# A change to a kernel

A Trainium2 kernel in raw Bass. Each change is traced through the code before it is run; then its result is given, and at the end why.

## The inputs

From the reference program:

~~~python
D_MODEL = 1024
BATCH = 1
SEQ = 128
DEPTH = 2
DEC_BATCH = 1
DEC_SEQ = 128
PAST_LEN = 128
GRID_W = 64
N_EVEN = (DEPTH + 1) // 2
N_ODD = DEPTH // 2
A_W = D_MODEL // 2
DH_A = 64
H_A = A_W // DH_A
NA_KH = 8
NA_KW = 16
QCB = 16
KCB = 32
NCB = GRID_W // QCB
B_W = D_MODEL // 2
DK = 128
DV = 128
H_B = B_W // DK
CONV_K = 3
CHUNK = 64
MIX_W = A_W + B_W
IN_COLS = 3 * A_W + 4 * B_W + 4 * H_B
POOL_WINDOWS = (2, 4, 8, 16)
POOL_G = D_MODEL // len(POOL_WINDOWS)
D_FF = 7 * D_MODEL // 2
N_EXP = 8
TOP_K = 2
EPS = 1e-6
NEG_INF = -1e30
kernel_name = 'hybrid_diffusion_prefix_step'
_drawn_inputs = setup_inputs
def setup_inputs(seed: int = 0) -> dict:
    key = jax.random.key(seed)
    keys = iter(jax.random.split(key, 40))
    def nrm(shape, scale):
        return jax.random.normal(next(keys), shape, jnp.float32) * scale
    d = D_MODEL
    dt = jnp.exp(jax.random.uniform(next(keys), (N_EVEN, 2, H_B), jnp.float32, math.log(1e-3), math.log(1e-1)))
    a_log = jnp.log(jax.random.uniform(next(keys), (N_EVEN, 2, H_B), jnp.float32, 1.0, 16.0))
    return {
        'x_prompt': nrm((BATCH, SEQ, d), 1.0),
        'x_sample': nrm((DEC_BATCH, DEC_SEQ, d), 1.0),
        'cache_k_ctx': nrm((DEC_BATCH, N_EVEN, PAST_LEN, H_A, DH_A), 1.0),
        'cache_v_ctx': nrm((DEC_BATCH, N_EVEN, PAST_LEN, H_A, DH_A), 1.0),
        'state_delta': nrm((DEC_BATCH, N_EVEN, 2, H_B, DK, DV), 0.1),
        'c': nrm((DEC_BATCH, d), 1.0),
        'c_ctx': nrm((d,), 1.0),
        'w_mod': nrm((DEPTH, d, 6 * d), 0.5 * d ** -0.5),
        'b_mod': nrm((DEPTH, 6 * d), 0.02),
        'norm_g': 1.0 + nrm((DEPTH, 2, d), 0.1),
        'final_g': 1.0 + nrm((d,), 0.1),
        'w_in': nrm((N_EVEN, d, IN_COLS), d ** -0.5),
        'conv_w': nrm((N_EVEN, CONV_K, 3 * B_W), CONV_K ** -0.5),
        'a_log': a_log,
        'dt_bias': dt + jnp.log(-jnp.expm1(-dt)),
        'rpb': nrm((N_EVEN, H_A, 2 * NA_KH - 1, 2 * NA_KW - 1), 0.1),
        'o_gain': 1.0 + nrm((N_EVEN, DV), 0.1),
        'w_out': nrm((N_EVEN, MIX_W, d), MIX_W ** -0.5),
        'ffn_gate': nrm((N_EVEN, d, D_FF), d ** -0.5),
        'ffn_up': nrm((N_EVEN, d, D_FF), d ** -0.5),
        'ffn_down': nrm((N_EVEN, D_FF, d), D_FF ** -0.5),
        'pool_w': nrm((N_ODD, len(POOL_WINDOWS), POOL_G, POOL_G), POOL_G ** -0.5),
        'pool_scale': 1.0 + nrm((N_ODD, d), 0.1),
        'w_router': nrm((N_ODD, d, N_EXP), d ** -0.5),
        'moe_gate': nrm((N_ODD, N_EXP, d, D_FF), d ** -0.5),
        'moe_up': nrm((N_ODD, N_EXP, d, D_FF), d ** -0.5),
        'moe_down': nrm((N_ODD, N_EXP, D_FF, d), D_FF ** -0.5),
    }
def setup_inputs(seed=0):
    import zlib
    import numpy as np
    out = dict(_drawn_inputs(seed))
    spreads = {}
    factors = {'rpb': 32.299, 'o_gain': 3.639, 'cache_k_ctx': 3.035}
    for name, (base, spread) in spreads.items():
        noise = np.random.default_rng([zlib.crc32(name.encode()), seed]).standard_normal(out[name].shape)
        drawn = base * np.exp(spread * noise) if base else spread * noise
        out[name] = __import__('jax').numpy.asarray(drawn.astype(out[name].dtype))
    for name, factor in factors.items():
        out[name] = (out[name] * factor).astype(out[name].dtype)
    return out
~~~

## The kernel

This version passes the check below. Parts that the changes do not touch are left out, as marked.

~~~python
from contextlib import ExitStack
import concourse.bass as bass
from concourse import mybir
F32 = mybir.dt.float32
R32 = mybir.dt.float32r
I32 = mybir.dt.int32
U32 = mybir.dt.uint32
BF16 = mybir.dt.bfloat16
ALU = mybir.AluOpType
ACT = mybir.ActivationFunctionType
AX = mybir.AxisListType
P = 128
D = 1024
KT = D // P
NB = 2
H_A, DH_A, A_W = 8, 64, 512
H_B, DK, B_W = 4, 128, 512
GRID_W = 64
# ... lines 19 to 23 left out
N_EXP = 8
# ... lines 25 to 28 left out
RAW = 6
SPLIT = 3
LEVELS = 7
MOD_FIRST = 4
MOD_WIN = 6
MOD_FFN = MOD_FIRST + MOD_WIN
WIN = 2 * MOD_FIRST
WOUT = WIN + 14 + 2 * MOD_WIN
FFN = WOUT + 4
FFN_CHUNK = 6 + 4
MOE = FFN + 4 + 4 + FFN_CHUNK * (NC - 1) + 2
UNROLL = 3
UNITS_E = 6 * NC
assert MOD_FFN + 2 * NC == 24 and (NC - 1) % UNROLL == 0
assert FFN_CHUNK * UNROLL % RAW == 0 and MOE % RAW == 0 and UNITS_E % RAW == 0
WIN_ORDER = (("b", 3), ("b", 4), ("b", 5), ("aq", 0), ("ak", 1), ("av", 2), ("z", 6))
SEMS = """LT_saved L_beta L_masked L_turned ab_saved ab_turned acc_added acc_zeroed act_step attnT_saved
attn_masked attn_turned band_ready band_scaled beta_ready bias_loaded bias_masked cache_loaded
cols_saved consts_ready conv_done conv_mid conv_sum counts_turned csil_ready csplit_ready ct_ready
decay_ready diag_ready diff_ready dve_step egc_ready finalg_loaded g_ready gates_saved gates_turned
# ... lines 49 to 55 stand in the diff
silu_ready silu_z small_loaded soft_in softplus_l sq_ready ss_turned st_ready state_saved
state_stored state_turned std_ready sumsq_ready tri_ready v_turned var_ready vnew_saved vnew_turned
weights_used x1_tmp x_loaded x_updated xg_hi xg_lo xn_ready xn_turned xx_saved xx_turned yT_hi
yT_lo y_hi y_lo y_ready y_stored y_turned yb_ready yp_ready yss_ready ystd_ready z_gained zr_ready""".split()
def win_unit(i, h=0):
# ... lines 61 to 63 left out
def ffn_unit(u):
    return FFN + 8 + FFN_CHUNK * u
def rep(ap, axis, n):
    shape = list(ap.shape)
    shape.insert(axis, n)
    return ap.unsqueeze(axis).broadcast_to(shape)
def build(nc, x_prompt, x_sample, cache_k, cache_v, state0, c, c_ctx, w_mod, b_mod, norm_g, final_g,
# ... lines 71 to 74 left out
    with top:
# ... lines 76 to 78 left out
        raw_full = [top.enter_context(nc.semaphore(f"raw_full{i}")) for i in range(RAW)]
        ps = top.enter_context(nc.psum_tensor("ps", [P, 8, 512], F32))
# ... lines 81 to 84 left out
        ident = sbuf(top, "ident", [P])
        ones = sbuf(top, "ones", [P])
        eps = sbuf(top, "eps", [1])
# ... lines 88 to 105 left out
        tri = sbuf(mixer, "tri", [4, P])
        lev = sbuf(mixer, "lev", [LEVELS, 2, P], BF16)
        b_ch = sbuf(mixer, "b_ch", [12, 256])
        R = sbuf(mixer, "R", [16, P])
# ... lines 110 to 114 left out
        bias = sbuf(mixer, "bias", [H_A, P])
# ... lines 116 to 122 left out
        sm = sbuf(mixer, "sm", [24, 16])
# ... lines 124 to 135 left out
        T = [sbuf(work, f"T{i}", [16, P]) for i in range(7)]
        work.close()
        decay, attn, LT, CTa, X, XT, M1 = T
# ... lines 139 to 175 left out
        finalg = diag[:, 0:2].rearrange("p a k n -> p (a k n)")
# ... lines 177 to 179 left out
        def load(sp, n, k, src, first=False):
            if not first:
                sp.wait_ge(s["lo_ready"], n - RAW + 1)
            sp.dma_start(raw[:, k % RAW], src).then_inc(raw_full[k % RAW], 16)
        def split_hi(act, n, k, turn):
            act.wait_ge(raw_full[k % RAW], 16 * turn)
            act.wait_ge(s["weights_used"], n + 1)
            nc.scalar.activation(w_hi[:, k % SPLIT], raw[:, k % RAW], ACT.Copy).then_inc(s["hi_ready"], 1)
        def split_lo(dve, n, k):
            dve.wait_ge(s["hi_ready"], n + 1)
            nc.vector.tensor_tensor(w_lo[:, k % SPLIT], raw[:, k % RAW], w_hi[:, k % SPLIT].bitcast(F32),
                                    ALU.subtract).then_inc(s["lo_ready"], 1)
# ... lines 192 to 195 left out
        def multiply(pe, n, k, xh, xl, kt0, banks, start, stop):
            pe.wait_ge(s["lo_ready"], n + 1)
            for i, (b, bank) in enumerate(banks):
                cut = slice(b * P, b * P + P)
# ... lines 200 to 277 left out
        def _(pool):
            steps = [0]
            def step(ins):
                steps[0] += 1
                ins.then_inc(s["pool_step"], 1)
                pool.wait_ge(s["pool_step"], steps[0])
# ... lines 284 to 290 left out
            nc.gpsimd.tensor_tensor(fold[:, :], ident[:, 0:2], ident[:, 2:4], ALU.add).then_inc(s["consts_ready"], 1)
# ... lines 292 to 296 left out
            pool.sem_inc(s["tri_ready"], 1)
            step(nc.gpsimd.memset(rev[:, :], 0.0))
            for r in range(NROW):
                cut = slice(r * GRID_W, (r + 1) * GRID_W)
                keep(rev[cut, cut], [[1, GRID_W]], 1 - GRID_W, 1, fill=1.0, op=ALU.not_equal)
            step(nc.gpsimd.memset(lev[:, :, :, :], 0.0))
            for l in range(LEVELS):
                h = 1 << l
                v = lev[:, l].rearrange("p d (b r) -> p d b r", r=2 * h)
# ... lines 306 to 313 left out
            for r in range(NROW):
                v = bias[r * GRID_W:(r + 1) * GRID_W].rearrange("p h (r c) -> p (h r) c", r=NROW)
# ... lines 316 to 319 left out
            pool.wait_ge(s["g_ready"], 1)
            pool.wait_ge(s["mod_cols_saved"], MOD_FFN)
            nc.gpsimd.tensor_copy(attn[:, :, :], rep(sm[:, 8], 2, P)).then_inc(s["grep_ready"], 1)
# ... lines 323 to 350 stand in the diff
                    nc.gpsimd.tensor_tensor(ct[:, 8 * b:8 * b + 8].rearrange("p (d h) n -> p d h n", d=2),
                                            LT[:, 8 * b:8 * b + 8].rearrange("p (d h) n -> p d h n", d=2),
                                            rep(lev[:, l], 2, H_B), ALU.mult).then_inc(s["ct_ready"], 1)
            pool.wait_ge(s["m1_turned"], 20)
            pool.wait_ge(s["kdf_ready"], 1)
            pool.wait_ge(s["ktok_saved"], 1)
            for d in range(2):
                nc.gpsimd.tensor_tensor(CTa[:, 4 * d:4 * d + 4], b_ch[:, 8:10].rearrange("p a (c n) -> p (a c) n", n=P),
                                        rep(sm[:, 13, 4 * d:4 * d + 4], 2, P), ALU.mult).then_inc(s["kd_ready"], 1)
# ... lines 360 to 362 left out
            def gates(i):
                pool.wait_ge(s["mod_cols_saved"], (MOD_FFN, MOD_FFN + 1, MOD_FFN + NC, MOD_FFN + NC)[i])
                if i == 2:
                    pool.wait_ge(s["pgate_ready"], 1)
                gate = pgate if i == 2 else mcol[:, i // 2, 24 * (i % 2) + 16:24 * (i % 2) + 24]
                if i:
                    pool.wait_ge(s["gates_turned"], i)
                for b in range(NB):
                    for h in range(2):
                        nc.gpsimd.tensor_tensor(diag[:, 2 * b + h], rep(ident[:, :], 1, 4),
                                                rep(gate[:, 4 * h:4 * h + 4, b], 2, P), ALU.mult)\
                            .then_inc(s["diag_ready"], 1)
# ... lines 375 to 393 left out
        def _(act):
            steps = [0]
            def step(ins):
                steps[0] += 1
                ins.then_inc(s["act_step"], 1)
                act.wait_ge(s["act_step"], steps[0])
            def fetch(dst, src, name):
                act.dma_start(dst, src).then_inc(s[name], 16)
# ... lines 402 to 419 left out
            def copy_row(n, m, j, bank):
                act.wait_ge(s["weights_used"], used(n))
                nc.scalar.activation(m[0:4, j], ps[0:4, bank, :], ACT.Copy).then_inc(s["mod_rows_copied"], 1)
            def norm(i):
# ... lines 424 to 432 left out
                nc.scalar.activation(std[:, :], var[:, :], ACT.Sqrt).then_inc(s["std_ready"], 1)
            def modulate(m, i, hTf, hTh=None):
                for b in range(NB):
                    act.wait_ge(s["xn_turned"], 2 * m + b + 1)
                    for t in range(4, KT):
                        last = nc.scalar.activation(hTf[:, t, b * P:b * P + P], ps[:, 4 + 2 * b + t // 4, (t % 4) * P:(t % 4 + 1) * P],
                                                    ACT.Identity, scale=scp[:, i, t, b:b + 1],
                                                    bias=mcol[:, i // 2, 24 * (i % 2) + t, b:b + 1])
# ... lines 441 to 456 left out
            def copy_proj(i):
# ... lines 458 to 468 left out
                nc.scalar.activation(out, src, ACT.Copy, scale=scale).then_inc(s["proj_saved"], 1)
# ... lines 470 to 487 left out
            nc.scalar.activation(sm[:, 4], sm[:, 3], ACT.Ln, bias=1.0).then_inc(s["softplus_l"], 1)
            def conv_tmp(t):
                return (LT if t < 8 else CTa)[:, 2 * (t % 8):2 * (t % 8) + 2]
            act.wait_ge(s["mod_cols_saved"], MOD_FFN)
# ... lines 492 to 495 left out
            nc.scalar.activation(kcT[:, :, :], ps[:, 4].rearrange("p (a n) -> p a n", n=P), ACT.Copy).then_inc(s["k_saved"], 1)
            nc.scalar.activation(kc[:, :], ps[:, 5], ACT.Copy).then_inc(s["k_saved"], 1)
# ... lines 498 to 500 left out
            for j in range(3):
                act.wait_ge(s["conv_sum"], 12 + 4 * j + 4)
                nc.scalar.activation(b_ch[:, 4 * j:4 * j + 4], (LT[:, 8 * j:8 * j + 8] if j < 2 else CTa[:, 0:8])
# ... lines 504 to 507 left out
            nc.scalar.activation(R.rearrange("p (a c) n -> p a (c n)", c=2), b_ch[:, 0:8], ACT.Square).then_inc(s["sq_ready"], 1)
            act.wait_ge(s["gc_saved"], 1)
            nc.scalar.activation(sm[:, 12], sm[:, 10], ACT.Exp).then_inc(s["egc_ready"], 1)
# ... lines 511 to 516 stand in the diff
            for b in range(NB):
                act.wait_ge(s["diff_ready"], b + 1)
                nc.scalar.activation(decay[:, 8 * b:8 * b + 8], decay[:, 8 * b:8 * b + 8], ACT.Exp, scale=-1.0)\
                    .then_inc(s["decay_ready"], 1)
            for i in range(3):
# ... lines 522 to 536 stand in the diff
                    nc.scalar.activation(M1[:, 4 * g:4 * g + 4].rearrange("p a n -> p (a n)"), ps[:, g], ACT.Copy)\
                        .then_inc(s["m1_saved"], 1)
            for g in range(4):
                act.wait_ge(s["vnew_turned"], g + 1)
                nc.scalar.activation(M1[:, 4 * g:4 * g + 4].rearrange("p a n -> p (a n)"), ps[:, g], ACT.Copy)\
                    .then_inc(s["vnew_saved"], 1)
            act.wait_ge(s["o_b_turned"], 2)
            nc.scalar.activation(y[:, 0, 512:1024], ps[:, 4], ACT.Copy).then_inc(s["ob0_ready"], 1)
            act.wait_ge(s["state_turned"], 1)
            nc.scalar.activation(CTa[:, 8:16].rearrange("p (a c) n -> p a (c n)", c=4), ps[:, 0:2, :], ACT.Copy)\
# ... lines 547 to 550 left out
            nc.scalar.activation(sm[:, 16, 0:8], sm[:, 15, 0:8], ACT.Sqrt).then_inc(s["ystd_ready"], 1)
            def save_gate(i):
                act.wait_ge(s["gates_turned"], i + 1)
                if i:
                    act.wait_ge(s["x_updated"], i)
                nc.scalar.activation(gate_bc.rearrange("p b (h n) -> p (b h) n", n=512), ps[:, 0:4, :], ACT.Copy)\
                    .then_inc(s["gates_saved"], 1)
            act.wait_ge(s["y_turned"], 2)
            act.wait_ge(s["state_stored"], 48)
# ... lines 560 to 566 stand in the diff
            modulate(1, 1, hTf1, hTh1)
            def ffn_split(n, k, turn, count):
                for i in range(count):
                    split_hi(act, n + i, k + i, turn + (k + i) // RAW + 1)
# ... lines 571 to 574 left out
            def ffn_boundary(n, k, turn, c):
                ffn_split(n, k, turn, 3)
                for b in range(NB):
                    act.wait_ge(s["h_turned"], NB * c + b + 1)
                    nc.scalar.activation(hcTh[:, :, b * P:b * P + P], ps[:, 2 * b, :].rearrange("p (t n) -> p t n", n=P),
# ... lines 580 to 586 stand in the diff
                for u in range(UNROLL):
                    k = ffn_unit(u)
                    n = k + FFN_CHUNK * UNROLL * r
                    turn = FFN_CHUNK * UNROLL // RAW * r
                    ffn_split(n, k, turn, 2)
                    copy_row(n - 1, m41, 1, 1)
                    ffn_split(n + 2, k + 2, turn, 2)
                    ffn_silu(n + 1)
                    ffn_split(n + 4, k + 4, turn, 2)
                    ffn_boundary(n + 6, k + 6, turn, UNROLL * r + u + 1)
            ffn_split(MOE - 2, MOE - 2, 0, 2)
            copy_row(MOE - 3, m41, 1, 1)
            save_gate(1)
            norm(2)
            fetch(poolw[:, :, :], pool_w[0].rearrange("g (t p) n -> p (g t) n", p=P), "poolw_loaded")
            save_gate(2)
# ... lines 603 to 609 stand in the diff
                nc.scalar.activation(htok_h[:, b], ps[:, 4 + 2 * b:6 + 2 * b, :], ACT.Copy).then_inc(s["htok_hi"], 1)
            act.wait_ge(s["route_dd"], 1)
            nc.scalar.activation(rt[:, 5, :, 1:2], rt[:, 5, :, 0:1], ACT.Exp).then_inc(s["route_exp"], 1)
            def save_gathered(q, cnt):
                act.wait_ge(s["gathered_hi"], cnt)
                nc.scalar.activation(hTh1[:, :, q * P:q * P + P].rearrange("p (a c) n -> p a c n", c=4),
                                     ps[:, 6:8, :].rearrange("p a (c n) -> p a c n", n=P), ACT.Copy).then_inc(s["xg_hi"], 1)
            def save_result(n_last):
                act.wait_ge(s["weights_used"], used(n_last))
                nc.scalar.activation(yh.rearrange("p (a n) -> p a n", n=512), ps[:, 2:4, :], ACT.Copy).then_inc(s["y_hi"], 1)
            def expert(n0, turn0, hbase, q, j):
                def save_hidden(cnt):
                    act.wait_ge(s["h_turned"], cnt + 1)
                    nc.scalar.activation(hcTh[:, :, 0:P], ps[:, 4, :].rearrange("p (t n) -> p t n", n=P), ACT.Copy)\
# ... lines 624 to 627 left out
                def chunk(cc, peeled):
                    m = n0 + 6 * cc - 2
                    for k in range(6):
# ... lines 631 to 634 left out
                        split_hi(act, m + k, 4 + k, turn0 + cc + (4 + k) // RAW)
                        if k == 3:
                            gate_silu(m + 1)
                for k in range(4):
                    split_hi(act, n0 + k, k, turn0 + 1)
# ... lines 640 to 645 left out
                    chunk(cc, 0)
                split_hi(act, n0 + UNITS_E - 2, 4, turn0 + NC)
                save_hidden(hbase + NC - 1)
# ... lines 649 to 654 stand in the diff
                with act.Fori(0, N_EXP // 2) as e2:
                    for q in range(2):
                        j = p * N_EXP + e2 * 2 + q
                        expert(MOE + UNITS_E * j, MOE // RAW + NC * j, NB * NC + NC * j, q, j)
# ... lines 659 to 661 left out
        def _(dve):
            steps = [0]
            VT = nc.vector.tensor_tensor
            def step(ins):
                steps[0] += 1
                ins.then_inc(s["dve_step"], 1)
                dve.wait_ge(s["dve_step"], steps[0])
# ... lines 669 to 681 left out
            def save_cols(count, bank, f, chunks=1):
                dve.wait_ge(s["mod_cols_turned"], count + 1)
                VT(mcol_all[:, bass.ds(4 * f, 4 * chunks), :],
                   ps[:, bank, 0:8 * chunks].rearrange("p (k b) -> p k b", b=NB),
                   rep(flat(bcol)[:, bass.ds(4 * f, 4 * chunks)], 2, NB), ALU.add).then_inc(s["mod_cols_saved"], 1)
            def scales(i, saved):
                dve.wait_ge(s["mod_cols_saved"], saved)
# ... lines 689 to 744 left out
            nc.vector.scalar_tensor_tensor(col(8).rearrange("p (b n) -> p b n", b=NB), col(7).rearrange("p (b n) -> p b n", b=NB),
                                           -1.0, rep(sm[:, 5, 0:8], 1, NB), ALU.mult, ALU.mult).then_inc(s["g_ready"], 1)
# ... lines 747 to 762 left out
            for b in range(NB):
                dve.wait_ge(s["gcrow_turned"], b + 1)
                for d in range(2):
                    cut = slice(8 * b + 4 * d, 8 * b + 4 * d + 4)
                    last = VT(decay[:, cut], ps[:, 6 + d].rearrange("p (h n) -> p h n", n=P),
                              rep(sm[:, 10, cut], 2, P), ALU.subtract)
                step(last)
                nc.vector.tensor_scalar(decay[:, 8 * b:8 * b + 8], decay[:, 8 * b:8 * b + 8], 0.0, None, ALU.max)\
                    .then_inc(s["diff_ready"], 1)
            PR = (X[:, 0:8], X[:, 8:16], XT[:, 0:8])
            mx = sm[:, 18:21].rearrange("p a (c n) -> p (a c) n", n=8)
            den = sm[:, 21:23].rearrange("p a (c n) -> p (a c) n", n=8)
            dve.wait_ge(s["bias_masked"], 1)
            for i in range(3):
                dve.wait_ge(s["scores_turned"], i + 1)
                nc.vector.tensor_reduce(mx[:, i], ps[:, 2 * i:2 * i + 2, :].rearrange("p a (c n) -> p (a c) n", n=P),
                                        AX.X, ALU.max).then_inc(s["mx_ready"], 1)
            dve.wait_ge(s["mx_ready"], 3)
            step(VT(mx[:, 3], mx[:, 1], mx[:, 2], ALU.max))
# ... lines 782 to 793 stand in the diff
                    last = VT(y[:, b, 0:512].rearrange("p (a r n) -> p a r n", r=2, n=DH_A)[:, :, par],
# ... lines 795 to 811 stand in the diff
            dve.wait_ge(s["egc_ready"], 1)
            for d in range(2):
                last = VT(R[:, 8 + 4 * d:12 + 4 * d], bank(6 + d), rep(sm[:, 12, 8 + 4 * d:12 + 4 * d], 2, P), ALU.mult)
            step(last)
            for d in range(2):
# ... lines 817 to 835 stand in the diff
                VT(XT[:, cut], rep(ident[:, :], 1, 4), XT[:, cut], ALU.subtract).then_inc(s["xx_saved"], 1)
            with dve.Fori(0, LEVELS - 1) as l:
                dve.wait_ge(s["xx_saved"], 4 * l + 4)
                for g in range(4):
                    cut = slice(4 * g, 4 * g + 4)
# ... lines 841 to 846 stand in the diff
            step(last)
            yb1 = y[:, 1, 512:1024].rearrange("p (h n) -> p h n", n=P)
            step(VT(yb1, bank(5), R[:, 0:4], ALU.add))
            step(VT(yb1, yb1, R[:, 4:8], ALU.add))
            dve.wait_ge(s["ob0_ready"], 1)
            for b in range(NB):
                yb = y[:, b, 512:1024].rearrange("p (h n) -> p h n", n=P)
                last = VT(R[:, 8 + 4 * b:12 + 4 * b], yb, yb, ALU.mult)
            step(last)
            step(nc.vector.tensor_reduce(sm[:, 14, 0:8], R[:, 8:16], AX.X, ALU.add))
            nc.vector.tensor_scalar(sm[:, 15, 0:8], sm[:, 14, 0:8], 1.0 / DK, EPS, ALU.mult, ALU.add).then_inc(s["yss_ready"], 1)
            dve.wait_ge(s["ystd_ready"], 1)
            dve.wait_ge(s["z_gained"], 1)
            step(nc.vector.reciprocal(sm[:, 17, 0:8], sm[:, 16, 0:8]))
            for b in range(NB):
                yb = y[:, b, 512:1024].rearrange("p (h n) -> p h n", n=P)
                last = VT(yb, yb, rep(sm[:, 17, 4 * b:4 * b + 4], 2, P), ALU.mult)
            step(last)
            VT(y[:, :, 512:1024], y[:, :, 512:1024], z[:, :, :], ALU.mult).then_inc(s["yb_ready"], 1)
            for b in range(NB):
# ... lines 867 to 873 stand in the diff
            def update(i, n_last):
                dve.wait_ge(s["gates_saved"], i + 1)
                if n_last is not None:
# ... lines 877 to 884 left out
            update(0, FFN - 1)
            norm(1)
            modulate(1, 1, hTf1, hTh1, hTl1)
            def ffn_lo(n, k, count):
                for i in range(count):
                    split_lo(dve, n + i, k + i)
# ... lines 891 to 895 left out
            def ffn_boundary(n, k, c, first=False):
                ffn_lo(n, k, 2)
                if not first:
                    save_cols(MOD_FFN + c - 1, 1, MOD_FFN + 2 * (c - 1), 2)
                for b in range(NB):
                    dve.wait_ge(s["hc_hi"], NB * c + b + 1)
# ... lines 902 to 908 stand in the diff
                for u in range(UNROLL):
                    k = ffn_unit(u)
                    n = k + FFN_CHUNK * UNROLL * r
                    ffn_lo(n, k, 6)
                    ffn_hidden(n + 3, UNROLL * r + u + 1)
                    ffn_boundary(n + 6, k + 6, UNROLL * r + u + 1)
            ffn_lo(MOE - 2, MOE - 2, 2)
# ... lines 916 to 919 left out
            VT(pgate[:, :, :], mcol[:, 1, 16:24], rep(pscale_cols, 2, NB), ALU.mult).then_inc(s["pgate_ready"], 1)
            dve.wait_ge(s["counts_turned"], 1)
            step(nc.vector.reciprocal(tmp[:, 0], ps[:, 3]))
            step(VT(flat(band), flat(band), tmp[:, 0], ALU.mult))
            VT(band[:, :, :], band[:, :, :], rep(ident[:, :], 1, 4), ALU.subtract).then_inc(s["band_scaled"], 1)
            norm(2)
            for b in range(NB):
                dve.wait_ge(s["pooled"], b + 1)
                VT(hTf1[:, :, b * P:b * P + P], ps[:, 2 * b:2 * b + 2, :].rearrange("p a (c n) -> p (a c) n", n=P),
                   rep(scp[:, 2, :, b], 2, P), ALU.mult).then_inc(s["yp_ready"], 1)
# ... lines 930 to 933 left out
            dve.wait_ge(s["logits_turned"], 1)
# ... lines 935 to 947 left out
            dve.sem_inc(s["mask_ready"], 1)
# ... lines 949 to 956 left out
            dve.wait_ge(s["pos_turned"], 1)
            step(nc.vector.scalar_tensor_tensor(rt[:, 11].rearrange("p b e -> p (b e)"), ps[:, 1, 0:16], 1.0,
                                                rt[:, 7].rearrange("p b e -> p (b e)"), ALU.add, ALU.mult))
            for q in range(NB):
                cut = slice(N_EXP * q, N_EXP * q + N_EXP)
# ... lines 962 to 1039 left out
            dve.wait_ge(s["gates_saved"], 4)
# ... lines 1041 to 1045 left out
            dve.wait_ge(s["finalg_loaded"], 16)
# ... lines 1047 to 1050 left out
        def _(pe):
            MM = nc.tensor.matmul
            def turn(out, src, n=P):
                return nc.tensor.transpose(out, src, ident[0:n, 0:n])
            pe.sem_inc(s["weights_used"], SPLIT)
            pe.wait_ge(s["consts_ready"], 1)
            pe.wait_ge(s["rows_loaded"], 96)
            turn(ps[:, 7, 0:92], rowsA[0:92, :], 92).then_inc(s["rows_turned"], 1)
            turn(ps[:, 6, 128:224], rowsB[0:96, :], 96).then_inc(s["rows_turned"], 1)
# ... lines 1060 to 1067 left out
            def mod_cols(m, slots, bank):
# ... lines 1069 to 1072 left out
                last.then_inc(s["mod_cols_turned"], 1)
# ... lines 1074 to 1080 left out
            for f in range(MOD_FIRST + 1):
                if f < MOD_FIRST:
                    if f == 3:
                        pe.wait_ge(s["mod_rows_copied"], 1)
                    mod_product(mod_unit(f), mod_unit(f), csp, f % 3)
                if f:
                    pe.wait_ge(s["mod_rows_copied"], f)
                    if f >= 2:
                        pe.wait_ge(s["mod_cols_saved"], f - 1)
# ... lines 1090 to 1097 left out
            for i, (kind, _) in enumerate(WIN_ORDER):
# ... lines 1099 to 1101 left out
                if i >= 2:
                    pe.wait_ge(s["proj_saved"], i - 1)
# ... lines 1104 to 1123 left out
                if i:
                    pe.wait_ge(s["mod_rows_copied"], f)
                if i < MOD_WIN:
                    mod_product(mod_unit(f), mod_unit(f), csp, 2)
                if i:
                    pe.wait_ge(s["mod_cols_saved"], f - 1)
                    mod_cols(m4, [(f - 1) % 3], 3)
            pe.wait_ge(s["proj_saved"], 7)
            pe.wait_ge(s["mod_cols_saved"], MOD_FFN)
# ... lines 1133 to 1139 left out
            pe.wait_ge(s["tri_ready"], 1)
# ... lines 1141 to 1144 left out
            MM(ps[:, 6, 16:32], ones[:, :], sm[:, 8], start=True, stop=True).then_inc(s["gc_turned"], 1)
            def scores(q_blk, kT, k0, bank0, biased):
                if biased:
                    for par in range(2):
                        MM(ps[:, bank0 + par, :], rev[:, :], bias.rearrange("p (a r) n -> p r a n", r=2)[:, par], start=True, stop=False)
                for a in range(4):
                    for par in range(2):
                        rowsl = slice(64 * par, 64 * par + 64)
# ... lines 1153 to 1162 left out
            for b in range(NB):
                if b:
                    pe.wait_ge(s["diff_ready"], b)
# ... lines 1166 to 1171 stand in the diff
            for i in range(3):
# ... lines 1173 to 1179 stand in the diff
                    cut = slice(h * DH_A, h * DH_A + DH_A)
                    last = MM(ps[:, b, cut], PT[b][:, at], vA[:, b, cut], start=True, stop=b == 0)
# ... lines 1182 to 1195 stand in the diff
                    MM(ps[:, b, h * P:h * P + P], tile(1, h, b), tile(1, h, b), start=True, stop=True)
                    MM(ps[:, 2 + b, h * P:h * P + P], tile(0, h, b), tile(1, h, b), start=True, stop=True)
            for b in range(NB):
                for h in range(H_B):
                    last = turn(ps[:, 4 + b, h * P:h * P + P], tile(2, h, b))
            last.then_inc(s["v_turned"], 1)
            for h in range(H_B):
                last = turn(ps[:, 6, h * P:h * P + P], tile(1, h, 0))
            last.then_inc(s["ktok_turned"], 1)
            pe.wait_ge(s["ktok_saved"], 1)
            for d in range(2):
# ... lines 1207 to 1220 stand in the diff
                for half in range(2):
                    l = 2 * r + half
                    ct = (CTa, decay)[half]
                    def m1(g):
# ... lines 1225 to 1227 left out
                        for i in range(4 * g, 4 * g + 4):
                            last = MM(ps[:, g, (i % 4) * P:(i % 4 + 1) * P], ct[:, i], X[:, i], start=True, stop=True)
                        last.then_inc(s["m1_turned"], 1)
                    def xx(g):
                        pe.wait_ge(s["m1_saved"], 4 * l + g + 1)
                        pe.wait_ge(s["xx_saved"], 4 * l + g + 3)
                        for i in range(4 * g, 4 * g + 4):
                            cut = slice((i % 4) * P, (i % 4 + 1) * P)
                            MM(ps[:, 4 + 2 * (g % 2), cut], XT[:, i], M1[:, i], start=True, stop=True)
                            last = MM(ps[:, 5 + 2 * (g % 2), cut], M1[:, i], XT[:, i], start=True, stop=True)
# ... lines 1238 to 1261 left out
            last.then_inc(s["qs_turned"], 1)
# ... lines 1263 to 1276 left out
            def gates(i):
                for q in range(4):
                    pe.wait_ge(s["diag_ready"], 4 * i + q + 1)
                    last = MM(ps[:, q, :], ones[:, :], diag[:, q].rearrange("p a n -> p (a n)"), start=True, stop=True)
                last.then_inc(s["gates_turned"], 1)
# ... lines 1282 to 1284 left out
            pe.wait_ge(s["gates_saved"], 1)
# ... lines 1286 to 1294 left out
            def ffn_boundary(n, k, c, first=False):
# ... lines 1296 to 1303 left out
                if not first:
                    pe.wait_ge(s["mod_cols_saved"], MOD_FFN + c)
# ... lines 1306 to 1312 left out
            with pe.Fori(0, (NC - 1) // UNROLL) as r:
                for u in range(UNROLL):
# ... lines 1315 to 1319 left out
                    pe.wait_ge(s["mod_rows_copied"], MOD_FFN + 2 * c)
# ... lines 1321 to 1323 left out
            pe.wait_ge(s["mod_rows_copied"], 24)
# ... lines 1325 to 1327 left out
            pe.wait_ge(s["gates_saved"], 2)
            mod_cols(m41, (0, 1), 1)
            pe.wait_ge(s["band_ready"], 1)
            MM(ps[:, 3, :], ones[:, :], flat(band), start=True, stop=True).then_inc(s["counts_turned"], 1)
            pe.wait_ge(s["band_scaled"], 1)
            for b in range(NB):
# ... lines 1334 to 1337 left out
                last.then_inc(s["pooled"], 1)
            pe.wait_ge(s["poolw_loaded"], 16)
# ... lines 1340 to 1342 left out
                    for t in range(2):
                        last = MM(ps[:, 4 + 2 * b + g // 2, (g % 2) * 256:(g % 2 + 1) * 256], hTf1[:, 2 * g + t, b * P:b * P + P],
                                  poolw[:, 2 * g + t, :], start=t == 0, stop=t == 1)
# ... lines 1346 to 1355 stand in the diff
                    last = MM(ps[:, 0, 8 * b:8 * b + 8], hTf1[:, t, b * P:b * P + P], w_rt[:, t, :], start=t == 0, stop=t == KT - 1)
            last.then_inc(s["logits_turned"], 1)
            for b in range(NB):
                for t in range(KT):
                    last = turn(ps[:, 4 + 2 * b + t // 4, (t % 4) * P:(t % 4 + 1) * P], hTf1[:, t, b * P:b * P + P])
                last.then_inc(s["htok_turned"], 1)
            pe.wait_ge(s["mask_ready"], 1)
            MM(ps[:, 1, 0:8], sup[:, :], rt[:, 7, 0], start=True, stop=True)
            MM(ps[:, 1, 8:16], ones[:, :], rt[:, 7, 0], start=True, stop=False)
            MM(ps[:, 1, 8:16], sup[:, :], rt[:, 7, 1], start=False, stop=True)
            MM(ps[:, 1, 16:24], ones[:, :], rt[:, 7, 0], start=True, stop=False)
            MM(ps[:, 1, 16:24], ones[:, :], rt[:, 7, 1], start=False, stop=True).then_inc(s["pos_turned"], 1)
            def gather_hi(cnt):
                pe.wait_ge(s["st_ready"], cnt)
                for b in range(NB):
                    turn(ps[:, 5, b * P:b * P + P], ST[:, b].bitcast(F32))
# ... lines 1372 to 1383 left out
            def expert(n0, hbase, q, j):
# ... lines 1385 to 1424 left out
                    turn_hidden(hbase + cc)
                pe.wait_ge(s["hc_lo"], hbase + NC)
# ... lines 1427 to 1436 stand in the diff
            with pe.Fori(0, passes) as p:
                with pe.Fori(0, N_EXP // 2) as e2:
# ... lines 1439 to 1445 left out
_INS = ["x_prompt", "x_sample", "cache_k_ctx", "cache_v_ctx", "state_delta", "c", "c_ctx", "w_mod", "b_mod", "norm_g",
        "final_g", "w_in", "conv_w", "a_log", "dt_bias", "rpb", "o_gain", "w_out", "ffn_gate", "ffn_up", "ffn_down",
# ... lines 1448 to 1465 left out
~~~

## The check

Each version is built for the chip and then run in the instruction-level simulator with its race detector on. The run must end, and the outputs must be finite and agree with the reference within bounds. A version can fail by a data race, a semaphore race, a deadlock, NaN or inf, wrong values, a read of memory that it has not written, or a refusal by the build. The simulator fills memory that was never written with NaN and refuses most reads of bytes that still belong to an earlier tile.

## Change 1, to the kernel above

~~~diff
--- before.py
+++ after.py
@@ -49,7 +49,7 @@
 gathered_hi gathered_lo gc_saved gc_turned gcrow_turned grep_ready hT_by_scalar
 hT_by_vector h_hi_ready h_lo_ready h_ready h_turned hc_hi hc_lo hi_ready htok_hi htok_lo
 htok_turned k_saved k_turned kd_ready kdf_ready kn_ready ks_turned ktok_saved ktok_turned lo_ready
-logits_turned m1_saved m1_turned mask_ready mod_cols_saved mod_cols_turned mod_rows_copied mx_ready
+len_diag len_inverse len_turned logits_turned m1_saved m1_turned mask_ready mod_cols_saved mod_cols_turned mod_rows_copied mx_ready
 npass_ready o_b_turned o_turned oa_ready ob0_ready pT_saved p_exp p_in p_turned pgate_ready pool_mixed
 pool_step pooled poolw_loaded pos_turned proj_saved qn_ready qs_turned result_zeroed rhs_ready
 route_dd route_exp rows_loaded rows_turned rq_ready s_saved scattered scores_turned scp_ready
@@ -323,28 +323,20 @@
             pool.wait_ge(s["silu_z"], 1)
             nc.gpsimd.tensor_tensor(z.rearrange("p b (h v) -> p (b h) v", v=DK), z.rearrange("p b (h v) -> p (b h) v", v=DK),
                                     rep(ogain[:, :], 1, 8), ALU.mult).then_inc(s["z_gained"], 1)
+            pool.wait_ge(s["len_inverse"], 1)
+            nc.gpsimd.tensor_tensor(LT[:, 0:8], rep(ident[:, :], 1, 8), rep(sm[:, 17, 0:8], 2, P), ALU.mult)\
+                .then_inc(s["len_diag"], 1)
             for b in range(NB):
                 pool.wait_ge(s["L_beta"], b + 1)
-                for t, m, name in ((decay, 2, "L_masked"), (attn, 0, "attn_masked")):
-                    v = t[:, 8 * b:8 * b + 8].rearrange("p (d h) n -> p d h n", d=2)
-                    nc.gpsimd.tensor_tensor(v, v, rep(tri[:, m:m + 2], 2, H_B), ALU.mult).then_inc(s[name], 1)
-            pool.wait_ge(s["oa_ready"], 2)
-            for g in range(4):
-                cut = slice(4 * g, 4 * g + 4)
-                if g % 2 == 0:
-                    pool.wait_ge(s["L_masked"], g // 2 + 1)
-                nc.gpsimd.tensor_tensor(X[:, cut], decay[:, cut], rep(lev[:, 0, 1 - g % 2], 1, 4), ALU.mult)\
-                    .then_inc(s["x1_tmp"], 1)
-            pool.wait_ge(s["LT_saved"], 1)
-            for g in range(4):
-                cut = slice(4 * g, 4 * g + 4)
-                nc.gpsimd.tensor_tensor(XT[:, cut], LT[:, cut], rep(lev[:, 0, g % 2], 1, 4), ALU.mult)\
-                    .then_inc(s["x1_tmp"], 1)
+                v = attn[:, 8 * b:8 * b + 8].rearrange("p (d h) n -> p d h n", d=2)
+                nc.gpsimd.tensor_tensor(v, v, rep(tri[:, 0:2], 2, H_B), ALU.mult).then_inc(s["attn_masked"], 1)
             for l in range(1, LEVELS):
                 ct = (CTa, decay)[(l - 1) % 2]
+                if l == 1:
+                    pool.wait_ge(s["LT_saved"], 1)
                 if l == 2:
                     pool.wait_ge(s["L_turned"], 1)
-                    pool.wait_ge(s["x1_tmp"], 8)
+                    pool.wait_ge(s["x1_tmp"], 1)
                 if l >= 3:
                     pool.wait_ge(s["m1_turned"], 4 * (l - 2))
                 for b in range(NB):
@@ -511,6 +503,8 @@
             nc.scalar.activation(sm[:, 13], sm[:, 11], ACT.Exp).then_inc(s["kdf_ready"], 1)
             PR = (X[:, 0:8], X[:, 8:16], XT[:, 0:8])
             PT = (M1[:, 0:8], M1[:, 8:16], XT[:, 8:16])
+            act.wait_ge(s["ss_turned"], 1)
+            nc.scalar.activation(sm[:, 16], ps[:, 6, 0:16], ACT.Sqrt, bias=eps[:, 0:1]).then_inc(s["rq_ready"], 1)
             for i in range(3):
                 act.wait_ge(s["p_in"], i + 1)
                 nc.scalar.activation(PR[i], PR[i], ACT.Exp).then_inc(s["p_exp"], 1)
@@ -522,15 +516,14 @@
                 act.wait_ge(s["p_turned"], i + 1)
                 nc.scalar.activation(PT[i].rearrange("p (a c) n -> p a (c n)", c=4), ps[:, 2 * i:2 * i + 2, :], ACT.Copy)\
                     .then_inc(s["pT_saved"], 1)
-            act.wait_ge(s["ss_turned"], 1)
-            nc.scalar.activation(LT.rearrange("p (a c) n -> p a (c n)", c=4), ps[:, 4:8, :], ACT.Sqrt, bias=eps[:, 0:1])\
-                .then_inc(s["rq_ready"], 1)
+            for n in range(WOUT, WOUT + SPLIT):
+                split_hi(act, n, n, n // RAW + 1)
             act.wait_ge(s["ktok_turned"], 1)
             nc.scalar.activation(b_ch[:, 8:10], ps[:, 6].rearrange("p (a n) -> p a n", a=2), ACT.Copy).then_inc(s["ktok_saved"], 1)
             act.wait_ge(s["L_turned"], 1)
-            nc.scalar.activation(LT.rearrange("p (a c) n -> p a (c n)", c=4), ps[:, 4:8, :], ACT.Copy).then_inc(s["LT_saved"], 1)
+            nc.scalar.activation(LT.rearrange("p (a c) n -> p a (c n)", c=4), ps[:, 0:4, :], ACT.Copy).then_inc(s["LT_saved"], 1)
             act.wait_ge(s["attn_turned"], 1)
-            nc.scalar.activation(attn.rearrange("p (a c) n -> p a (c n)", c=4), ps[:, 0:4, :], ACT.Copy).then_inc(s["attnT_saved"], 1)
+            nc.scalar.activation(attn.rearrange("p (a c) n -> p a (c n)", c=4), ps[:, 4:8, :], ACT.Copy).then_inc(s["attnT_saved"], 1)
             with act.Fori(0, LEVELS - 1) as l:
                 for g in range(4):
                     act.wait_ge(s["m1_turned"], 4 * l + g + 1)
@@ -560,7 +553,7 @@
             for b in range(NB):
                 nc.scalar.activation(hTh1[:, :, b * P:b * P + P], ps[:, 2 * b:2 * b + 2, :].rearrange("p a (c n) -> p (a c) n", n=P),
                                      ACT.Copy).then_inc(s["yT_hi"], 1)
-            for n in range(WOUT, FFN):
+            for n in range(WOUT + SPLIT, FFN + 2):
                 split_hi(act, n, n, n // RAW + 1)
             save_gate(0)
             norm(1)
@@ -580,7 +573,7 @@
                                          ACT.Copy).then_inc(s["hc_hi"], 1)
                 ffn_split(n + 3, k + 3, turn, 1)
                 copy_row(n + 1, m41, 0, 3)
-            ffn_split(FFN, FFN, 0, 4)
+            ffn_split(FFN + 2, FFN + 2, 0, 2)
             ffn_silu(FFN + 1)
             ffn_boundary(FFN + 4, FFN + 4, 0, 0)
             with act.Fori(0, (NC - 1) // UNROLL) as r:
@@ -603,7 +596,6 @@
             norm(3)
             fetch(w_rt[:, :, :], w_router[0].rearrange("(t p) e -> p t e", p=P), "poolw_loaded")
             modulate(2, 3, hTf1)
-            save_gate(3)
             fetch(finalg, final_g.partition_broadcast(P), "finalg_loaded")
             for b in range(NB):
                 act.wait_ge(s["htok_turned"], b + 1)
@@ -649,6 +641,7 @@
                 split_hi(act, n0 + UNITS_E - 1, 5, turn0 + NC)
             act.wait_ge(s["npass_ready"], 1)
             passes = nc.scalar.value_load(npass[0:1, 0:1], min_val=1, max_val=2)
+            save_gate(3)
             save_gathered(0, 1)
             act.wait_ge(s["result_zeroed"], 1)
             with act.Fori(0, passes) as p:
@@ -782,12 +775,22 @@
             for i in range(3):
                 VT(PR[i], ps[:, 2 * i:2 * i + 2, :].rearrange("p a (c n) -> p (a c) n", n=P),
                    rep(mx[:, 0 if i == 0 else 3], 2, P), ALU.subtract).then_inc(s["p_in"], 1)
+            dve.wait_ge(s["rq_ready"], 1)
+            nc.vector.reciprocal(sm[:, 17], sm[:, 16]).then_inc(s["len_inverse"], 1)
+            dve.wait_ge(s["len_inverse"], 1)
+            VT(LT[:, 8:16], rep(ident[:, :], 1, 8), rep(sm[:, 17, 8:16], 2, P), ALU.mult).then_inc(s["len_diag"], 1)
             for i in range(3):
                 dve.wait_ge(s["p_exp"], i + 1)
                 last = nc.vector.tensor_reduce(den[:, i], PR[i], AX.X, ALU.add)
             step(last)
             step(VT(den[:, 1], den[:, 1], den[:, 2], ALU.add))
             step(nc.vector.reciprocal(den[:, 0:2], den[:, 0:2]))
+            dve.wait_ge(s["len_turned"], 1)
+            qv = b_ch[:, 0:4].rearrange("p a (c n) -> p (a c) n", n=P)
+            kv = b_ch[:, 4:8].rearrange("p a (c n) -> p (a c) n", n=P)
+            inv = ps[:, 4:8, :].rearrange("p a (c n) -> p (a c) n", n=P)
+            VT(kv, kv, inv[:, 8:16], ALU.mult).then_inc(s["kn_ready"], 1)
+            nc.vector.scalar_tensor_tensor(qv, qv, DK ** -0.5, inv[:, 0:8], ALU.mult, ALU.mult).then_inc(s["qn_ready"], 1)
             for b in range(NB):
                 dve.wait_ge(s["o_turned"], b + 1)
                 for par in range(2):
@@ -795,17 +798,34 @@
                               ps[:, b].rearrange("p (a r n) -> p a r n", r=2, n=DH_A)[:, :, par],
                               rep(den[:, b, 4 * par:4 * par + 4], 2, DH_A), ALU.mult)
                 last.then_inc(s["oa_ready"], 1)
-            dve.wait_ge(s["rq_ready"], 1)
-            step(nc.vector.reciprocal(LT[:, :, :], LT[:, :, :]))
-            qv = b_ch[:, 0:4].rearrange("p a (c n) -> p (a c) n", n=P)
-            kv = b_ch[:, 4:8].rearrange("p a (c n) -> p (a c) n", n=P)
-            nc.vector.scalar_tensor_tensor(qv, qv, DK ** -0.5, LT[:, 0:8], ALU.mult, ALU.mult).then_inc(s["qn_ready"], 1)
-            VT(kv, kv, LT[:, 8:16], ALU.mult).then_inc(s["kn_ready"], 1)
+            def bank(i):
+                return ps[:, i].rearrange("p (h n) -> p h n", n=P)
+            for n in range(WOUT, WOUT + 2):
+                split_lo(dve, n, n)
+            for b in range(NB):
+                dve.wait_ge(s["decay_ready"], b + 1)
+                for d in range(2):
+                    cut = slice(8 * b + 4 * d, 8 * b + 4 * d + 4)
+                    last = VT(attn[:, cut], bank(2 + b), decay[:, cut], ALU.mult)
+                step(last)
+                for d in range(2):
+                    cut = slice(8 * b + 4 * d, 8 * b + 4 * d + 4)
+                    last = VT(decay[:, cut], bank(b), decay[:, cut], ALU.mult)
+                step(last)
+                VT(decay[:, 8 * b:8 * b + 8], decay[:, 8 * b:8 * b + 8], rep(sm[:, 9, 8 * b:8 * b + 8], 2, P), ALU.mult)\
+                    .then_inc(s["L_beta"], 1)
+                dve.wait_ge(s["L_beta"], b + 1)
+                dve.wait_ge(s["tri_ready"], 1)
+                v = decay[:, 8 * b:8 * b + 8].rearrange("p (d h) n -> p d h n", d=2)
+                VT(v, v, rep(tri[:, 2:4], 2, H_B), ALU.mult).then_inc(s["L_masked"], 1)
+            dve.wait_ge(s["L_masked"], 2)
+            for g in range(4):
+                cut = slice(4 * g, 4 * g + 4)
+                last = VT(X[:, cut], decay[:, cut], rep(lev[:, 0, 1 - g % 2], 1, 4), ALU.mult)
+            last.then_inc(s["x1_tmp"], 1)
             dve.wait_ge(s["v_turned"], 1)
             dve.wait_ge(s["beta_ready"], 1)
             dve.wait_ge(s["gc_saved"], 1)
-            def bank(i):
-                return ps[:, i].rearrange("p (h n) -> p h n", n=P)
             for d in range(2):
                 VT(R[:, 4 * d:4 * d + 4], bank(4), rep(sm[:, 9, 4 * d:4 * d + 4], 2, P), ALU.mult)
             dve.wait_ge(s["ks_turned"], 1)
@@ -817,19 +837,11 @@
                 last = VT(R[:, 8 + 4 * d:12 + 4 * d], bank(5), R[:, 8 + 4 * d:12 + 4 * d], ALU.subtract)
             step(last)
             VT(R[:, 8:16], R[:, 8:16], rep(sm[:, 9, 8:16], 2, P), ALU.mult).then_inc(s["rhs_ready"], 1)
-            for b in range(NB):
-                dve.wait_ge(s["decay_ready"], b + 1)
-                for d in range(2):
-                    cut = slice(8 * b + 4 * d, 8 * b + 4 * d + 4)
-                    last = VT(attn[:, cut], bank(2 + b), decay[:, cut], ALU.mult)
-                step(last)
-                for d in range(2):
-                    cut = slice(8 * b + 4 * d, 8 * b + 4 * d + 4)
-                    last = VT(decay[:, cut], bank(b), decay[:, cut], ALU.mult)
-                step(last)
-                VT(decay[:, 8 * b:8 * b + 8], decay[:, 8 * b:8 * b + 8], rep(sm[:, 9, 8 * b:8 * b + 8], 2, P), ALU.mult)\
-                    .then_inc(s["L_beta"], 1)
-            dve.wait_ge(s["x1_tmp"], 8)
+            dve.wait_ge(s["LT_saved"], 1)
+            for g in range(4):
+                cut = slice(4 * g, 4 * g + 4)
+                last = VT(XT[:, cut], LT[:, cut], rep(lev[:, 0, g % 2], 1, 4), ALU.mult)
+            step(last)
             for g in range(4):
                 cut = slice(4 * g, 4 * g + 4)
                 VT(X[:, cut], rep(ident[:, :], 1, 4), X[:, cut], ALU.subtract)
@@ -841,6 +853,7 @@
                     dve.wait_ge(s["xx_turned"], 4 * l + g + 1)
                     VT(X[:, cut], X[:, cut], bank(4 + 2 * (g % 2)), ALU.subtract)
                     VT(XT[:, cut], XT[:, cut], bank(5 + 2 * (g % 2)), ALU.subtract).then_inc(s["xx_saved"], 1)
+            split_lo(dve, WOUT + 2, WOUT + 2)
             dve.wait_ge(s["qs_turned"], 1)
             for d in range(2):
                 last = VT(R[:, 4 * d:4 * d + 4], bank(6 + d), rep(sm[:, 12, 8 + 4 * d:12 + 4 * d], 2, P), ALU.mult)
@@ -867,7 +880,7 @@
                 dve.wait_ge(s["yT_hi"], b + 1)
                 VT(hTl1[:, :, b * P:b * P + P], ps[:, 2 * b:2 * b + 2, :].rearrange("p a (c n) -> p (a c) n", n=P),
                    hTh1[:, :, b * P:b * P + P].bitcast(F32), ALU.subtract).then_inc(s["yT_lo"], 1)
-            for n in range(WOUT, FFN):
+            for n in range(WOUT + SPLIT, FFN + 2):
                 split_lo(dve, n, n)
             step(nc.vector.memset(csp1.bitcast(F32), 0.0))
             split_conditions(csp1)
@@ -902,7 +915,7 @@
                     VT(hcTl[:, :, b * P:b * P + P], ps[:, 2 * b, :].rearrange("p (t n) -> p t n", n=P),
                        hcTh[:, :, b * P:b * P + P].bitcast(F32), ALU.subtract).then_inc(s["hc_lo"], 1)
                 ffn_lo(n + 2, k + 2, 2)
-            ffn_lo(FFN, FFN, 4)
+            ffn_lo(FFN + 2, FFN + 2, 2)
             ffn_hidden(FFN + 3, 0)
             ffn_boundary(FFN + 4, FFN + 4, 0, first=True)
             with dve.Fori(0, (NC - 1) // UNROLL) as r:
@@ -1166,6 +1179,11 @@
                 for i in range(8):
                     last = MM(ps[:, 6 + i // 4, (i % 4) * P:(i % 4 + 1) * P], attn[:, 8 * b + i], tri[:, 1 - i // 4], start=True, stop=True)
                 last.then_inc(s["gcrow_turned"], 1)
+            pe.wait_ge(s["sq_ready"], 1)
+            pe.wait_ge(s["diff_ready"], 2)
+            for i in range(16):
+                last = MM(ps[:, 6, i:i + 1], R[:, i], ones[:, 0:1], start=True, stop=True)
+            last.then_inc(s["ss_turned"], 1)
             PR = (X[:, 0:8], X[:, 8:16], XT[:, 0:8])
             PT = (M1[:, 0:8], M1[:, 8:16], XT[:, 8:16])
             pe.wait_ge(s["p_exp"], 3)
@@ -1173,7 +1191,13 @@
                 for h in range(8):
                     last = turn(ps[:, 2 * i + h // 4, (h % 4) * P:(h % 4 + 1) * P], PR[i][:, h])
                 last.then_inc(s["p_turned"], 1)
-            pe.wait_ge(s["pT_saved"], 3)
+            pe.wait_ge(s["len_diag"], 2)
+            for i in range(4):
+                if i == 2:
+                    pe.wait_ge(s["pT_saved"], 3)
+                last = MM(ps[:, 4 + (i + 2) % 4, :], ones[:, :], LT[:, 4 * ((i + 2) % 4):4 * ((i + 2) % 4) + 4].rearrange("p a n -> p (a n)"),
+                          start=True, stop=True)
+            last.then_inc(s["len_turned"], 1)
             for b in range(NB):
                 for h in range(H_A):
                     at = 4 * (h % 2) + h // 2
@@ -1182,14 +1206,10 @@
                     if b:
                         last = MM(ps[:, b, cut], PT[2][:, at], vc[:, cut], start=False, stop=True)
                 last.then_inc(s["o_turned"], 1)
-            pe.wait_ge(s["sq_ready"], 1)
-            pe.wait_ge(s["diff_ready"], 2)
-            for i in range(4):
-                last = MM(ps[:, 4 + i, :], ones[:, :], R[:, 4 * i:4 * i + 4].rearrange("p a n -> p (a n)"), start=True, stop=True)
-            last.then_inc(s["ss_turned"], 1)
             def tile(i, h, b):
                 return b_ch[:, 4 * i + h, b * P:b * P + P]
             pe.wait_ge(s["kn_ready"], 1)
+            pe.wait_ge(s["qn_ready"], 1)
             pe.wait_ge(s["oa_ready"], 2)
             for b in range(NB):
                 for h in range(H_B):
@@ -1207,14 +1227,14 @@
                 for h in range(H_B):
                     last = MM(ps[:, 6 + d, h * P:h * P + P], tile(1, h, 1), s0[:, d, h], start=True, stop=True)
             last.then_inc(s["ks_turned"], 1)
-            pe.wait_ge(s["rhs_ready"], 1)
             pe.wait_ge(s["L_masked"], 2)
             for i in range(16):
-                last = turn(ps[:, 4 + i // 4, (i % 4) * P:(i % 4 + 1) * P], decay[:, i])
+                last = turn(ps[:, i // 4, (i % 4) * P:(i % 4 + 1) * P], decay[:, i])
             last.then_inc(s["L_turned"], 1)
             pe.wait_ge(s["attn_masked"], 2)
+            pe.wait_ge(s["rhs_ready"], 1)
             for i in range(16):
-                last = turn(ps[:, i // 4, (i % 4) * P:(i % 4 + 1) * P], attn[:, i])
+                last = turn(ps[:, 4 + i // 4, (i % 4) * P:(i % 4 + 1) * P], attn[:, i])
             last.then_inc(s["attn_turned"], 1)
             pe.wait_ge(s["attnT_saved"], 1)
             with pe.Fori(0, (LEVELS - 1) // 2) as r:
@@ -1346,10 +1366,9 @@
             last.then_inc(s["pool_mixed"], 1)
             gates(2)
             turn_xn(2, 3, xn1)
-            gates(3)
             pe.wait_ge(s["hT_by_vector"], 6)
             pe.wait_ge(s["hT_by_scalar"], 6)
-            pe.wait_ge(s["gates_saved"], 4)
+            pe.wait_ge(s["gates_saved"], 3)
             pe.wait_ge(s["poolw_loaded"], 32)
             for b in range(NB):
                 for t in range(KT):
@@ -1427,10 +1446,12 @@
                 down_proj(n0 + UNITS_E - 2, 4, stop=True)
             pe.wait_ge(s["npass_ready"], 1)
             passes = nc.tensor.value_load(npass[0:1, 0:1], min_val=1, max_val=2)
+            gates(3)
             pe.wait_ge(s["htok_lo"], 2)
             gather_hi(1)
             pe.wait_ge(s["xg_hi"], 1)
             gather_part(htok_l, "gathered_lo")
+            pe.wait_ge(s["gates_saved"], 4)
             for k in range(2):
                 last = MM(ps[:, 2 + k, :], zr[:, 0:P], zr[:, P:P + 512], start=True, stop=True)
             last.then_inc(s["result_zeroed"], 1)
~~~

### Trace

1. Hunks, in diff order.
- SEMS: adds `len_diag`, `len_inverse`, `len_turned`.
- Pool: writes diagonal `LT[:, 0:8]`; keeps the attn mask; loses the decay mask, X and XT products. Waits `LT_saved` at l == 1 and `x1_tmp` 1 at l == 2.
- ACT: Sqrt now reads `ps[:, 6, 0:16]` into `sm[:, 16]`, before the `p_exp` loop.
- ACT: splits WOUT..WOUT+2 early; LT copied from banks 0-3, attn from banks 4-7.
- ACT: the later split ranges shift by SPLIT and by 2.
- ACT: `save_gate(3)` moves from before the `finalg` fetch to after the `npass` load.
- DVE: reciprocal of `sm[:, 16]` into `sm[:, 17]`, diagonal `LT[:, 8:16]`, norm products read from banks 4-7.
- DVE: two early split_lo calls; the attn/decay products, decay mask and X product move ahead of `v_turned`; XT product after `LT_saved`.
- DVE: split_lo(WOUT+2) after the levels; the later ranges shift.
- PE: 16 one-column products into bank 6; ones × LT into banks 6, 7, 4, 5; a `qn_ready` wait; L transposes to banks 0-3, attn transposes to banks 4-7.
- PE: `gates(3)` moves after the `npass` load; `gates_saved` 3 earlier, 4 before `result_zeroed`.

2. Lengths. `MM(ps[:, 6, i:i+1], R[:, i], ones[:, 0:1], start=True...)` gives [128 tokens, 1], the sum of squares over dk. R index is 2h+b, with 0:8 for q and 8:16 for k, by the `c=2` rearrange of `R`, into which `b_ch[:, 0:8]` is squared. `sm` is [24, 16], so rows 16 and 17 hold 16 columns each, and `mx` starts at row 18. Does bank 6 still have a reader? `pe.wait_ge(s["diff_ready"], 2)` closes that. Each product is a single start=True group, so clearing the other columns' bits loses nothing (the Trainium skill's PSUM page: bits are cleared, not data).

3. Broadcast. ones × diag(1/len) puts 1/len[n] in every partition, so `inv[:, 8:16]` matches `kv` and `inv[:, 0:8]` matches `qv`. Order of banks for i = 0, 1, 2, 3: (i+2)%4 gives 6, 7, 4, 5. Bank 6 was read by Sqrt; `len_diag` 2 follows `len_inverse`, which follows `rq_ready`. Banks 4 and 5 hold the third P transpose until `pT_saved` 3, waited at i == 2. Each product takes one PSUM tensor operand, which is legal for VectorE.

4. LT reuse. Could Pool or DVE overwrite conv data? ACT reads LT into b_ch before the Square that raises `sq_ready`; PE waits that, ACT waits `ss_turned`, then `rq_ready` follows. Closed. The ACT copy into LT waits `L_turned`, later on PE than the ones × LT products, and matmuls complete in program order.

5. Circular wait? ACT waits `ss_turned`, which needs `diff_ready` 2 from DVE, before any `p_exp` use. DVE raises `p_in` 3 and then waits `rq_ready`, which ACT raises before its p loop. Pool waits `silu_z` before `len_inverse`; the old chain L_masked → L_turned → LT_saved already required `silu_z` earlier on ACT than LT_saved, and all the ACT lines left out before that point stand ahead of the new Sqrt. No cycle shows.

6. Moved DVE products. PE does
`pe.wait_ge(s["oa_ready"], 2)`, then `MM(ps[:, b, h * P:h * P + P], tile(1, h, b), ...)` and `MM(ps[:, 2 + b, ...], tile(0, h, b), tile(1, h, b), ...)` for b = 0, 1. None of these increments anything; the first increment afterwards is `last.then_inc(s["v_turned"], 1)`, after the V transposes. The new DVE order after `oa_ready` is: `split_lo(dve, n, n)` for WOUT and WOUT+1, `dve.wait_ge(s["decay_ready"], b + 1)`, then `VT(attn[:, cut], bank(2 + b), decay[:, cut], ALU.mult)` and `VT(decay[:, cut], bank(b), ...)`. Only below, after X, stands `dve.wait_ge(s["v_turned"], 1)`. Does an earlier wait imply the products are finished?

7. Candidates, one by one. `decay_ready` is raised by ACT after `diff_ready`, long before these products. `split_lo` waits `hi_ready`; for WOUT and WOUT+1 ACT raises it after `raw_full` and `weights_used` n+1. With the initial SPLIT = 3, the value WOUT+2 covers units up to WOUT-2, all of them ahead of the q·k products. The `step` waits are on DVE's own counter. `o_turned` and `len_turned` are earlier on PE. `tri_ready` comes from Pool's constants. The hunk is continuous, so no unseen wait stands between.

8. First trip, b = 0. DVE's second `oa_ready` increment releases PE into writing banks 0, 2, 1, 3, while DVE proceeds through two splits and reads bank 2, then bank 0. Nothing orders that read after PE's write. The old code had `v_turned` and `ks_turned` before the same reads. Engines are independent, and the PSUM page says a TensorE write against a VectorE read in one bank × quadrant must be semaphore-guarded. This is an unordered PSUM access on every schedule, even where the splits happen to give PE enough time. For b = 1, bank(3) and bank(1) are equally unguarded.

9. L and attn transposes. L into banks 0-3 waits `L_masked` 2, after DVE's last read of them. Attn into banks 4-7 waits `rhs_ready`, after R's use of banks 4-7; the ktok copy of bank 6 is covered by `ktok_saved`. X's old P data was read by PE before `p_turned` and by the `den` reductions, which DVE's `step(last)` waits for. XT[:, 8:16], read as PT[2], is rewritten only after `LT_saved`. These close.

10. Splits. Early ACT splits cover WOUT..WOUT+2, and the DVE splits are two plus one; each then goes to FFN+1, and FFN+2..FFN+3 follow. The totals match, with each unit split once.

11. `finalg` move. `finalg = diag[:, 0:2]...` aliases the gate diagonals. ACT formerly passed `save_gate(3)`, hence `gates_turned` 4, before `fetch(finalg, ...)`. Now the fetch comes directly after `modulate(2, 3, hTf1)`, which implies only that `gates(2)` is over on PE. Pool's `gates(3)` waits `gates_turned` 3 and writes `diag[:, 0..3]`, while PE reads `diag[:, q]` in `gates(3)` only after `npass_ready`. Does anything hold the DMA? `act.dma_start` has no added wait. The DMA therefore writes diag[:, 0:2] unordered with Pool's write and PE's read; it can also corrupt gate 3 or the final gain. This is a second data race, later in the program.

12. Weighing. The arithmetic of the new normalisation and the slot counts hold. Two orders were lost: the q·k/k·k products against DVE's reads of banks 0-3, and the finalg load against the last gate diagonals. The first is met earliest and needs no unlucky timing to be unordered; wrong values would be only a consequence. The forecast is a data race on PSUM banks 0 and 2.

Verdict before the run: it fails with a data race (chance of passing: 3 in 100).

### Result

The version failed with a data race.

~~~text
PsumBankConflict: PSUM bank conflict (core 0): PE WRITE(ps) and the earlier DVE READ(ps) both use PSUM bank 2, partitions 0-31, and nothing orders them: the earlier instruction is DVE instruction #128 and engine PE is only synchronized with DVE instructions through #124.
Prior Instruction I-2179 : DVE TensorTensor out=[dt.float32@T1_set+512:[[2048, 128], [1, 512]]] in=[dt.float32@ps_set+1024:[[4096, 128], [1, 512]], dt.float32@T0_set+512:[[2048, 128], [1, 512]]] op=AluOpType.mult  update:S[dve_step]++1
Current Instruction I-4167 :  PE Matmult out=[dt.float32@ps_set+1024:[[4096, 128], [1, 128]]] in=[dt.float32@b_ch_set+1024:[[3072, 128], [1, 128]], dt.float32@b_ch_set:[[3072, 128], [1, 128]]] start_tensor_calc=True stop_tensor_calc=True tile_size=(128, 128) tile_position=(0, 0) 
~~~

## Trying a fix

Step 8 found this: PE's product `MM(ps[:, 2 + b, ...])` writes bank 2 with no order against DVE #128, the moved `attn` multiply, as PE knows DVE only through #124. `v_turned` must precede the loop. Its companion `beta_ready` guards `sm[:, 9]`; step 11's `finalg` load needs `gates_turned` 4.

~~~diff
--- before.py
+++ after.py
@@ -597,5 +597,4 @@
             fetch(w_rt[:, :, :], w_router[0].rearrange("(t p) e -> p t e", p=P), "poolw_loaded")
             modulate(2, 3, hTf1)
-            fetch(finalg, final_g.partition_broadcast(P), "finalg_loaded")
             for b in range(NB):
                 act.wait_ge(s["htok_turned"], b + 1)
@@ -643,4 +642,5 @@
             passes = nc.scalar.value_load(npass[0:1, 0:1], min_val=1, max_val=2)
             save_gate(3)
+            fetch(finalg, final_g.partition_broadcast(P), "finalg_loaded")
             save_gathered(0, 1)
             act.wait_ge(s["result_zeroed"], 1)
@@ -803,4 +803,7 @@
             for n in range(WOUT, WOUT + 2):
                 split_lo(dve, n, n)
+            dve.wait_ge(s["v_turned"], 1)
+            dve.wait_ge(s["beta_ready"], 1)
+            dve.wait_ge(s["gc_saved"], 1)
             for b in range(NB):
                 dve.wait_ge(s["decay_ready"], b + 1)
@@ -824,7 +827,4 @@
                 last = VT(X[:, cut], decay[:, cut], rep(lev[:, 0, 1 - g % 2], 1, 4), ALU.mult)
             last.then_inc(s["x1_tmp"], 1)
-            dve.wait_ge(s["v_turned"], 1)
-            dve.wait_ge(s["beta_ready"], 1)
-            dve.wait_ge(s["gc_saved"], 1)
             for d in range(2):
                 VT(R[:, 4 * d:4 * d + 4], bank(4), rep(sm[:, 9, 4 * d:4 * d + 4], 2, P), ALU.mult)
~~~

`v_turned` follows all products on PE and needs only `kn_ready`, `qn_ready` and `oa_ready`, raised earlier by DVE, so the moved wait orders the reads of banks 0 to 3 without a cycle. The `finalg` load now follows `gates_turned` 4, past the last diagonal writes and reads. The main remaining risk is the late `save_gate(3)`: left-out lines may reuse banks 0 to 3 or `gate_bc`. No count changes, so a pass is likely. Chance of passing: 80 in 100.

The patched version passed the check.

The run confirms the patched version in the simulator; it was not run on a chip. The patch cures both races but over-orders: `v_turned` also covers the V transposes and makes b = 0 wait for the b = 1 products. That "`beta_ready` guards `sm[:, 9]`" is a guess at left-out lines. No run tested that move, the `gc_saved` move or the `finalg` move alone. No other printed place needs mending.

## Why change 1 failed

A wait for an increment on a compute instruction also covers that engine's compute instructions before it, so a read moved above the wait loses that cover unless something else gives it. Before the change, `v_turned` stood ahead of DVE's reads of banks 0 to 3, and PE raises it after the products, since matmuls complete in program order. The Trainium skill's PSUM page gives the rule: engines sharing a bank × quadrant need a semaphore between them. A chip could be harmed too, by stale operands or a bank collision.

The trace in hindsight. Steps 6 to 8 decided it, and they hold. Step 5 leaned on left-out lines for where `silu_z` is raised; the patched version keeps that order, and it ended without a deadlock in the simulator. Step 12 counts two lost orders and does not ask about `beta_ready`: its wait also ended up below the moved multiply that reads `sm[:, 9]`. The lines that write `sm[:, 9]` and raise `beta_ready` are left out, so a third lost order can be neither shown nor excluded. The second fault, of step 11, was not reached by the failing run. The patched version does not have it, because the fetch now follows `save_gate(3)`, which waits for `gates_turned` 4. That fault alone was not run.

To carry over. When a consumer block is moved above an existing semaphore wait, list every producer that wait covered, and check that the moved reads of each PSUM bank still follow an increment raised after the matmuls that write it. When a wait moves away from in front of a DMA, check the aliases of the DMA's destination as well.
